# A change to a kernel

A Trainium2 kernel in raw Bass. Each change is traced through the code before it is run; then its result is given, and at the end why.

## The inputs

From the reference program:

~~~python
D_MODEL = 1024
BATCH = 1
SEQ = 256
DEPTH = 1
DEC_BATCH = 8
DEC_SEQ = 4
PAST_LEN = 2048
PAGE_SIZE = 128
D_MIX = D_MODEL
D_RET = D_MIX // 2
D_MOBA = D_MIX - D_RET
RET_HEADS = 4
RET_DK = D_RET // RET_HEADS
RET_DV = D_RET // RET_HEADS
RET_CHUNK = 128
MOBA_HEADS = 8
MOBA_HD = D_MOBA // MOBA_HEADS
MOBA_BLOCK = 256
MOBA_TOPK = 3
MOBA_Q_BLOCK = 64
N_EXPERTS = 32
TOP_K = 4
D_FF = D_MODEL
SWIGLU_LIMIT = 7.0
SWIGLU_ALPHA = 1.702
ROPE_BASE = 10000.0
EPS = 1e-5
D_IN = 4 * D_RET + 3 * D_MOBA
SPLIT_POINTS = (D_RET, 2 * D_RET, 3 * D_RET, 4 * D_RET, 4 * D_RET + D_MOBA, 4 * D_RET + 2 * D_MOBA)
NEG = -1e30
kernel_name = 'hymba_retention_moba_moe_step'
_drawn_inputs = setup_inputs
def setup_inputs(seed: int = 0) -> dict:
    key = jax.random.key(seed)
    ks = jax.random.split(key, 18)
    f32 = jnp.float32
    n_pages = PAST_LEN // PAGE_SIZE
    n_used = DEC_BATCH * n_pages
    n_phys = n_used + n_used // 4
    def nrm(k, shape, s):
        return jax.random.normal(k, shape, f32) * s
    return {
        'x_prompt': nrm(ks[0], (BATCH, SEQ, D_MODEL), 1.0),
        'x_sample': nrm(ks[1], (DEC_BATCH, DEC_SEQ, D_MODEL), 1.0),
        'cache_k': nrm(ks[2], (DEPTH, n_phys, PAGE_SIZE, MOBA_HEADS, MOBA_HD), 1.0),
        'cache_v': nrm(ks[3], (DEPTH, n_phys, PAGE_SIZE, MOBA_HEADS, MOBA_HD), 1.0),
        'state_ret': nrm(ks[4], (DEPTH, DEC_BATCH, RET_HEADS, RET_DK, RET_DV), 0.3),
        'page_table': jax.random.permutation(ks[5], n_phys)[:n_used].reshape(DEC_BATCH, n_pages).astype(jnp.int32),
        'norm1_g': 1.0 + nrm(ks[6], (DEPTH, D_MODEL), 0.02),
        'w_in': nrm(ks[7], (DEPTH, D_MODEL, D_IN), D_MODEL ** -0.5),
        'ret_norm_g': 1.0 + nrm(ks[8], (DEPTH, D_RET), 0.02),
        'w_out': nrm(ks[9], (DEPTH, D_MIX, D_MODEL), D_MIX ** -0.5),
        'norm2_g': 1.0 + nrm(ks[10], (DEPTH, D_MODEL), 0.02),
        'router_w': nrm(ks[11], (DEPTH, D_MODEL, N_EXPERTS), D_MODEL ** -0.5),
        'router_b': nrm(ks[12], (DEPTH, N_EXPERTS), 0.01),
        'w_gate_up': nrm(ks[13], (DEPTH, N_EXPERTS, D_MODEL, 2 * D_FF), D_MODEL ** -0.5),
        'b_gate_up': nrm(ks[14], (DEPTH, N_EXPERTS, 2 * D_FF), 0.01),
        'w_down': nrm(ks[15], (DEPTH, N_EXPERTS, D_FF, D_MODEL), D_FF ** -0.5),
        'b_down': nrm(ks[16], (DEPTH, N_EXPERTS, D_MODEL), 0.01),
        'final_norm_g': 1.0 + nrm(ks[17], (D_MODEL,), 0.02),
    }
def setup_inputs(seed=0):
    import zlib
    import numpy as np
    out = dict(_drawn_inputs(seed))
    spreads = {}
    factors = {'b_gate_up': 8.0, 'b_down': 8.0, 'final_norm_g': 2.853}
    for name, (base, spread) in spreads.items():
        noise = np.random.default_rng([zlib.crc32(name.encode()), seed]).standard_normal(out[name].shape)
        drawn = base * np.exp(spread * noise) if base else spread * noise
        out[name] = __import__('jax').numpy.asarray(drawn.astype(out[name].dtype))
    for name, factor in factors.items():
        out[name] = (out[name] * factor).astype(out[name].dtype)
    return out
~~~

## The kernel

This version passes the check below. Parts that the changes do not touch are left out, as marked.

~~~python
from contextlib import ExitStack
import numpy as np
import concourse.bass as bass
from concourse import mybir
F32 = mybir.dt.float32
I32 = mybir.dt.int32
U32 = mybir.dt.uint32
ALU = mybir.AluOpType
ACT = mybir.ActivationFunctionType
AXX = mybir.AxisListType.X
P = 128
D = 1024
# ... lines 13 to 16 left out
PAGES = 16
TILES = 3
TOK = LP + NS
COLS = (P, P, NS)
E = 32
F2 = 2048
SLOTS = 64
PAIRS = E // 2
ROUNDS = -(-TOK // SLOTS)
EXTRA = 18
RING = 9
WSLOT = 4096
PLACE = (7, 0, 6, 4, 5, 3, 1, 2)
PARTS = 6
TAIL_BANKS = ((3, 4), (6, 7))
LAST_PAIR = (0, 1, 2, 3, 6, 7, 8, 9, 4, 5, 10, 11)
BIG = 1.0e4
NEG = -1.0e30
EPS = 1e-5
RH = 4
MH = 8
SCALE = 64 ** -0.5
KSCALE = 128 ** -0.5
# ... lines 40 to 42 left out
FIRST_XT = (3, 4)
# ... lines 44 to 47 left out
def shape_constants():
# ... lines 49 to 71 left out
    seq, step = np.arange(NS) // 4, np.arange(NS) % 4
    same = seq[:, None] == seq[None, :]
# ... lines 74 to 91 left out
    put("seq_mask", (seq[:, None] == np.arange(SEQS)[None]) * 1.0)
# ... lines 93 to 129 left out
def build_kernel(nc, t, table, outs):
    with ExitStack() as ctx:
# ... lines 132 to 136 left out
        arena = ctx.enter_context(nc.sbuf_tensor("arena", [P, WORDS], F32))
        psum = ctx.enter_context(nc.psum_tensor("psum", [P, 8, 512], F32))
# ... lines 139 to 147 left out
        DN = 16384
# ... lines 149 to 154 left out
        z_rg = at(DN + 3072, TILES, 512)
# ... lines 156 to 158 left out
        KV = DN + 8192
        C0 = KV + 8192
# ... lines 161 to 169 left out
        stat = at(cur, 64); cur += 64
        LT = cur
        own_s = at(cur, 2, NS); cur += 2 * NS
        sm = at(cur, 2, 64); cur += 128
        pm = at(cur, 64); cur += 64
        page_all = at(cur, SEQS * PAGES).bitcast(I32)
        cur += SEQS * PAGES
# ... lines 177 to 183 stand in the diff
        k_raw = at(KV, 4, 4 * 512)
        HT = cur; cur += 2304
        h_t = at(HT, KC, TOK)
        Z = cur; cur += 4608
        z = at(Z, 3, TILES, 512)
        rot_q = at(Z, TILES, RH, P)
        rot_k = at(Z + TILES * 512, TILES, RH, P)
        ret_o, sig_g = rot_q, rot_k
        k_dec = at(Z + 2 * TILES * 512, TILES, RH, P)
        mv_s = at(cur, 512); cur += 512
        SR = cur; cur += 4096
        s_raw = at(SR, 2, PAGES * P)
# ... lines 196 to 213 left out
        def o_raw(g):
            return at(SR + 2048 * g, 4, 512)
# ... lines 216 to 218 left out
        SLOT_AT = [WSLOT * place for place in PLACE] + [Q]
# ... lines 220 to 274 left out
        before = at(RW + 154, 2, 64)
# ... lines 276 to 297 left out
        cv = t["cache_v"][0].rearrange("n (b r) h d -> (n b) (r h d)", r=8)
        n_phys = cv.shape[0] // 16
# ... lines 300 to 306 left out
        v_in = [sem(f"v_in{i}") for i in range(3)]
        k_in = [sem(f"k_in{i}") for i in range(4)]
        v_rows_ready = sem("v_rows_ready")
        k_rows_ready, k_trans, k_scored = map(sem, ("k_rows_ready", "k_trans", "k_scored"))
# ... lines 311 to 313 left out
        a_full, a_empty, d_full, d_empty = map(sem, ("a_full", "a_empty", "d_full", "d_empty"))
# ... lines 315 to 320 left out
        v_used = sem("v_used")
        o_evac = [sem(f"o_evac{i}") for i in range(2)]
# ... lines 323 to 350 left out
        mark = {}
        block = ctx.enter_context(nc.Block())
        def wait_all(engine, marks):
            for semaphore, value in marks:
                engine.wait_ge(semaphore, value)
        def extra_pairs(engine):
            engine.wait_ge(over_ready, 1)
# ... lines 358 to 364 stand in the diff
            A = Ring((0, 1), a_full, a_empty)
            V = Ring((2, 3), d_full, d_empty)
            mm, tr = nc.tensor.matmul, nc.tensor.transpose
            def transposes(ring, blocks, rows=P):
                ring.wait_empty(pe)
                b = ring.bank()
# ... lines 371 to 402 left out
            pe.wait_ge(a_empty, n_x)
            pe.wait_ge(d_empty, V.n)
            def sample_part(b):
                if b == 0:
                    pe.wait_ge(win_in[0], 16)
                w = win[:, b % 3]
                A.wait_empty(pe)
                for k in range(KC):
                    for j in range(4):
                        last = mm(psum[NS * j:NS * (j + 1), A.bank(), 0:P],
                                  h_t[:, k, LP:TOK], w[:, k, j * P:(j + 1) * P],
                                  start=k == 0, stop=k == KC - 1)
                return A.filled(last)
            def k_unit(u):
                g, n = u // PAGES, u % PAGES
                bank = (4, 6)[u // 4 % 2]
                pe.wait_ge(k_trans, u + 1)
                if u == 0:
                    pe.wait_ge(qk_ready, 1)
                if u % 4 == 0 and u >= 8:
                    pe.wait_ge(s_evac, u // 4 - 1)
                kt = kt_sb[:, u % 2, :].rearrange("p (e t) -> p e t", e=16)
                for x in range(4):
                    for c in range(4):
                        last = mm(psum[NS * c:NS * (c + 1), bank, P * (n % 4):P * (n % 4 + 1)],
# ... lines 428 to 430 left out
            def prompt_part(b, tile, amid=None):
                units = UNITS_IN[2 * b + tile]
                first = sum(UNITS_IN[0:2 * b + tile])
                if tile == 0 and b:
                    pe.wait_ge(win_in[b % 3], 16 * (b // 3 + 1))
                w = win[:, b % 3]
                A.wait_empty(pe)
                bank = A.bank()
                for k in range(KC):
                    last = mm(psum[:, bank, :], h_t[:, k, tile * P:(tile + 1) * P],
                              w[:, k, :], start=k == 0, stop=k == KC - 1)
                    if k == KC - 1:
                        n = A.filled(last)
                    else:
                        place_loop(2)
                    for u in range(first + units * k // KC, first + units * (k + 1) // KC):
                        k_unit(u)
                    if k == 3 and amid is not None:
                        value_set(amid)
                return n
# ... lines 451 to 455 left out
            mark["q_sample"] = (a_full, sample_part(0), q_bank)
            prompt_part(0, 0)
            mq = prompt_part(0, 1)
            mark["block0"] = (a_full, A.n)
            prompt_part(1, 0)
            prompt_part(1, 1)
            mk = sample_part(1)
            mark["block1"] = (a_full, A.n)
            mark["z1"] = [(a_empty, mk)]
            pe.wait_ge(a_empty, mq)
            slot_transposes(0)
            prompt_part(2, 0)
            pe.wait_ge(a_empty, mk)
            mkt = slot_transposes(1)
            prompt_part(2, 1)
            pe.wait_ge(q_own_ready, 1)
            pe.wait_ge(a_empty, mkt[2])
# ... lines 473 to 476 left out
            last.then_inc(own_full, 1)
            mv = sample_part(2)
            mark["block2"] = (a_full, A.n)
            mark["z2"] = [(a_empty, mv)]
            prompt_part(3, 0)
            prompt_part(3, 1)
# ... lines 483 to 493 stand in the diff
                half, r0 = part // 2, 4 * (part % 2)
                n = transposes(A, [s_raw[:, g, 1024 * half + r:1024 * (half + 1):8] for r in range(r0, r0 + 4)])
                pt_done[g, half] = n
            pt_done, own_done, summed = {}, {}, {}
            def own_transposes(g):
                pe.wait_ge(own_probs, g + 1)
                V.wait_empty(pe)
                tr(psum[0:NS, V.bank(), 0:P], own_s[:, g, :], ident)
                pe.wait_ge(o_recip, g + 1)
                for s in range(4):
                    last = mm(psum[NS * s:NS * (s + 1), V.bank(), P:P + 1], ident[:, s::4], sm[:, g, 50:51],
                              start=True, stop=True)
                own_done[g] = V.filled(last)
# ... lines 507 to 515 stand in the diff
                if s == 0:
                    pe.wait_ge(a_empty, pt_done[g, half])
                pe.wait_ge(v_in[n % 3], 16 * (n // 3 + 1))
                pt = pt_sb(g, half)
                for r in range(8):
                    j = r % 4
                    last = mm(psum[NS * j:NS * (j + 1), bank, :], pt[:, r, s::4], v_raw(n)[:, r, :],
                              start=half == 0 and r < 4, stop=half == 1 and r >= 4, skip_group_check=True)
                last.then_inc(v_used, 1)
            def sum_groups(g):
                pe.wait_ge(o_evac[0], 2 * g + 2)
                pe.wait_ge(o_evac[1], 2 * g + 2)
# ... lines 528 to 533 left out
                for s in range(4):
                    last = mm(psum[NS * s:NS * (s + 1), V.bank(), :], const("expert"), o_raw(g)[:, s, :],
                              start=False, stop=True, skip_group_check=True)
                summed[g] = V.filled(last)
                mark[f"sum{g}"] = (d_full, summed[g])
                mark[f"o_norm{g}"] = (d_empty, summed[g])
            def o_transposes(g):
# ... lines 541 to 555 stand in the diff
                    r = 64 * (h % 2)
                    tile, w = (0, P) if u < 2 else (1, LP)
                    last = mm(psum[:, V.bank(), n * w:(n + 1) * w],
# ... lines 559 to 582 stand in the diff
                ring.wait_empty(pe)
                b = ring.bank()
                for c in range(2):
                    for u in range(2):
                        h = 2 * (2 * half + c) + u
                        o = psum[64 * u:64 * (u + 1), b, c * LP:(c + 1) * LP]
                        n0, n1 = HEADS0.index(h), 8 + 2 * HEADS1.index(h)
                        mm(o[:, 0:P], z[:, 2, 0, 64 * h:64 * (h + 1)], pt_prompt[:, n0, :],
                           start=True, stop=True)
                        mm(o[:, P:LP], z[:, 2, 0, 64 * h:64 * (h + 1)], pt_prompt[:, n1, :],
                           start=True, stop=False)
                        last = mm(o[:, P:LP], z[:, 2, 1, 64 * h:64 * (h + 1)],
# ... lines 595 to 601 stand in the diff
            sum_groups(0)
            pe.wait_ge(rot_done, 2)
            rt = []
            for src, sample_ring in ((rot_q, A), (rot_k, V)):
                for tile, ring in ((0, A), (1, V), (2, sample_ring)):
                    r = COLS[tile]
                    rt.append((ring, transposes(ring, [src[0:r, tile, c, :] for c in range(4)], r)))
            p_transposes(1, 2)
            p_transposes(1, 3)
            o_transposes(0)
            value_set(8)
# ... lines 613 to 616 left out
            value_set(9)
# ... lines 618 to 629 left out
            for tile, ring in ((0, A), (1, V)):
# ... lines 631 to 635 left out
                if tile == 0:
                    n_st1 = n
                    mark["st1"] = (a_empty, n)
            value_set(10)
# ... lines 640 to 645 left out
            def output_sample(half):
# ... lines 647 to 652 left out
                mark[f"w_out_s{half}"] = (a_empty, A.filled(last))
            def retention_output(tile):
# ... lines 655 to 662 left out
                mark["ret_out"] = (a_empty, A.filled(last))
# ... lines 664 to 677 left out
            pe.wait_ge(a_empty, n_st1)
            retention_output(0)
            retention_output(1)
            value_set(11)
# ... lines 682 to 693 left out
            value_set(12)
# ... lines 695 to 697 left out
            value_set(13)
            sample_state(2)
            value_set(14)
            pe.wait_ge(o_evac[0], 4)
            pe.wait_ge(win_in[2], 16 * 3)
            output_part(0, 1, 6, attention)
            value_set(15)
# ... lines 705 to 732 left out
            pe.wait_ge(a_empty, A.n)
# ... lines 734 to 746 left out
            pe.wait_ge(a_empty, n_2)
# ... lines 748 to 755 left out
            pe.wait_ge(a_empty, A.n)
# ... lines 757 to 786 left out
            def gather(n, kk, first=False):
                pe.wait_ge(sel_ready, n + 1)
                home, at_col = (FIRST_XT, 0) if first and kk else ((6, 7), 2 * P * kk)
                for m in range(2):
                    for bank in range(2):
                        cols = slice(512 * bank + 256 * kk + m, 512 * bank + 256 * (kk + 1), 2)
                        o = psum[:, home[bank], at_col + P * m:at_col + P * (m + 1)]
# ... lines 794 to 796 left out
                    for bank in range(2):
                        cols = slice(512 * bank + 256 * kk + m, 512 * bank + 256 * (kk + 1), 2)
                        o = psum[:, home[bank], at_col + P * m:at_col + P * (m + 1)]
# ... lines 800 to 804 left out
                elif first:
# ... lines 806 to 976 left out
            def in_turn(i, half):
                return lambda part: ((12 * half + part) % RING, i * 64 + 16 * ((12 * half + part) // RING + 1))
            def in_extra(n):
                return lambda part: (part % RING, n * 32 + (16 * (part // RING) - 144)) if part % RING < 3 else \
                    (part, n * 16 + 96)
# ... lines 982 to 1001 left out
        def _(act):
            A = Ring((0, 1), a_full, a_empty)
# ... lines 1004 to 1008 left out
            def copy(out, in_, scale=1.0):
                return nc.scalar.activation(out, in_, ACT.Copy, scale=scale)
            def evacuate(out, rows=P, width=512):
                A.wait_full(act)
                A.emptied(copy(out, psum[0:rows, A.bank(), 0:width]))
            def evacuate_sample(out):
                A.wait_full(act)
                for j in range(4):
                    ins = copy(out[:, P * j:P * (j + 1)], psum[NS * j:NS * (j + 1), A.bank(), 0:P])
                A.emptied(ins)
            def evacuate_scaled(dst, w, tile, chunks, gains):
                A.wait_full(act)
                for n, k in enumerate(chunks):
                    ins = copy(dst[:, k, tile * P:tile * P + w],
                               psum[:, A.bank(), n * w:(n + 1) * w], scale=gains[:, k:k + 1])
                A.emptied(ins)
            def evacuate_t(dst, tile):
                w = COLS[tile]
                A.wait_full(act)
                A.emptied(copy(dst[:, 0:4, tile * P:tile * P + w],
# ... lines 1029 to 1042 left out
            copy(x_sb[0:NS, 2, :], x_sb[0:NS, 2, :], scale=stat[0:NS, 8:9]).then_inc(x_scaled, 1)
# ... lines 1044 to 1047 left out
            square(0)
            square(1)
            square_root(slice(0, 2))
            act.wait_ge(x_rstd, 2)
            act.wait_ge(zeroed, 2)
            def evacuate_block(dst, tile=0):
                A.wait_full(act)
                A.emptied(copy(dst[:, tile, :], psum[:, A.bank(), :], scale=stat[:, 6 + tile:7 + tile]))
            def evacuate_scores(n):
                act.wait_ge(k_scored, 4 * n + 4)
                copy(s_raw[:, n // 4, 512 * (n % 4):512 * (n % 4 + 1)], psum[:, (4, 6)[n % 2], :])\
                    .then_inc(s_evac, 1)
            def probabilities(g):
                act.wait_ge(soft_bias, g + 1)
                for b in range(8):
                    s = s_raw[:, g, 256 * b:256 * (b + 1)]
                    ins = nc.scalar.activation(s, s, ACT.Exp, bias=sm[:, g, 24 + b:25 + b],
                                               scale=SCALE, accum_out=sm[:, g, 40 + b:41 + b])
                ins.then_inc(probs_ready, 1)
                nc.scalar.activation(own_s[:, g, :], own_s[:, g, :], ACT.Exp,
                                     bias=sm[:, g, 32:33], scale=SCALE,
                                     accum_out=sm[:, g, 48:49]).then_inc(own_probs, 1)
            def evacuate_pt(g, part):
                half = part // 2
                if g == 1 and part == 0:
                    act.wait_ge(rot_done, 2)
                if g == 1 and part == 2:
                    act.wait_ge(v_used, 7)
# ... lines 1076 to 1082 stand in the diff
            evacuate_block(z[:, 0], 1)
            evacuate_scores(0)
            evacuate_block(z[:, 1])
            evacuate_scores(1)
            evacuate_block(z[:, 1], 1)
            evacuate_scores(2)
# ... lines 1089 to 1092 left out
            act.wait_ge(a_empty, A.n)
            act.wait_ge(qk_zero, 2)
            for u in range(2):
                for g in range(2):
                    dst = q_own[64 * u:64 * (u + 1), g, :, 16 * u:16 * (u + 1)]
                    src = mq_t[64 * u:64 * (u + 1), :, LP + 16 * g:LP + 16 * (g + 1)]
                    ins = copy(dst.rearrange("p c (i s) -> p c s i", i=4), src.rearrange("p c (s i) -> p c s i", s=4))
            ins.then_inc(q_own_ready, 1)
            evacuate_block(z[:, 2])
# ... lines 1102 to 1104 left out
            evacuate_block(z[:, 2], 1)
            evacuate_scores(3)
            evacuate_sample(z[0:NS, 2, 2, :])
            act.wait_ge(a_empty, A.n)
            copy(mv_s[0:NS, :], z[0:NS, 2, 2, :]).then_inc(mvs_ready, 1)
            evacuate_block(z[:, 0])
            evacuate_scores(4)
# ... lines 1112 to 1129 stand in the diff
                                           bias=pm[:, 16 + b:17 + b], scale=SCALE,
                                           accum_out=pm[:, 32 + b:33 + b])
            for h in range(MH):
                s = s_prompt[:, 8 + 2 * h:10 + 2 * h, :]
# ... lines 1134 to 1149 stand in the diff
            evacuate_t(rq_t, 2)
            evacuate_t(rk_t, 0)
            evacuate_pt(1, 2)
            evacuate_pt(1, 3)
            evacuate(qd_t.rearrange("p h t -> p (h t)"))
            evacuate_sequence(4)
            evacuate(st1.rearrange("p h t -> p (h t)"))
# ... lines 1157 to 1162 left out
            nc.scalar.activation(sig_g, z_rg.rearrange("p t (h d) -> p t h d", h=RH),
# ... lines 1164 to 1167 left out
            evacuate_sequence(6)
# ... lines 1169 to 1176 left out
            def scaled(n, tile):
                act.wait_ge(y_rstd, n + 1)
                copy(hn[:, tile, :], y[:, tile, :], scale=stat[:, 15 + tile:16 + tile])\
                    .then_inc(hn_ready, 1)
            def turned(tile, k0, chunks):
                w = COLS[tile]
                A.wait_full(act)
                A.emptied(copy(h2_t[:, k0:k0 + chunks, H2[tile]:H2[tile] + w],
# ... lines 1185 to 1194 left out
            copy(lg_t[:, 0:P + NS], psum[:, 4, P:2 * P + NS]).then_inc(lg_copied, 1)
# ... lines 1196 to 1198 left out
            copy(hn[NS:2 * NS, 2, :], hn[0:NS, 2, :]).then_inc(hn_copied, 1)
# ... lines 1200 to 1210 left out
            def gathered(n, chunks=range(KC)):
                act.wait_ge(xt_full, n + 1)
                for k in chunks:
                    ins = copy(xt[:, k, :], psum[:, 6 + k // 4, P * (k % 4):P * (k % 4 + 1)],
                               scale=gain[:, 20 + 4 * (k % 2) + k // 2:21 + 4 * (k % 2) + k // 2])
                ins.then_inc(xt_ready, 1)
            def pair(n, ahead):
                for e in range(2):
# ... lines 1219 to 1221 left out
                    copy(at_sb.rearrange("p q t -> p (q t)"), psum[:, 5, :]).then_inc(at_ready, 1)
                    if e == 0:
                        act.wait_ge(sgt_full, n + 2)
                        copy(sgt, psum[:, 7, 0:TILES * P]).then_inc(sgt_ready, 1)
                    elif ahead:
                        gathered(n + 1)
                    act.wait_ge(w_used, n * 12 + PARTS * (e + 1))
                    for g in range(2):
                        ins = copy(out2[64 * e:64 * (e + 1), 512 * g:512 * (g + 1)],
                                   psum[64 * g:64 * (g + 1), 2, :])
                    ins.then_inc(out_ready, 1)
            def last_pair(n):
                for e in range(2):
# ... lines 1235 to 1237 left out
                    copy((at_last if e else at_sb).rearrange("p q t -> p (q t)"), psum[:, 5, :]).then_inc(at_ready, 1)
                    if e == 0:
                        act.wait_ge(sgt_full, n + 2)
                        copy(sgt, psum[:, 0, 0:TILES * P]).then_inc(sgt_ready, 1)
                nc.scalar.activation(stat[:, 63:64], stat[:, 9:10], ACT.Sqrt, scale=1.0 / D, bias=const("eps"))
                act.wait_ge(w_used, n * 12 + 10)
                copy(out2[0:64, 0:512], psum[0:64, 2, :])
                copy(out2[0:64, 512:1024], psum[64:128, 2, :]).then_inc(out_ready, 1)
                act.wait_ge(w_used, n * 12 + 12)
                copy(out2[64:128, 0:512], psum[0:64, 1, :]).then_inc(out_ready, 1)
            def gathered_first():
                act.wait_ge(xt_first, 1)
                for k in range(4):
# ... lines 1251 to 1253 left out
                    ins = copy(xt[:, k, :], psum[:, (6, FIRST_XT[0])[k // 2], P * (k % 2):P * (k % 2 + 1)],
# ... lines 1255 to 1281 left out
        def _(dve):
# ... lines 1283 to 1311 left out
            for s in range(4):
                part = slice(32 * s, 32 * (s + 1))
                ins = v.tensor_scalar(k_rows[part].rearrange("p (g n) -> p g n", g=2),
                                      page_all[part].rearrange("p (g s n) -> p s g n", g=2, s=4)[:, s],
                                      32.0, const("lane")[part, 0:1], ALU.mult, ALU.add)
# ... lines 1317 to 1326 left out
            def k_transposes(first, last):
                for u in range(first, last):
                    dve.wait_ge(k_in[u % 4], 16 * (u // 4 + 1))
                    if u >= 2:
                        dve.wait_ge(k_scored, u - 1)
                    v.transpose(kt_sb[:, u % 2, :].rearrange("p (e b r) -> p r e b", e=16, b=32),
                                k_raw[:, u % 4, :]).then_inc(k_trans, 1)
            k_transposes(0, 1)
# ... lines 1335 to 1341 left out
            link(v.reduce_sum(v_first, v_pages, axis=AXX))
            v.tensor_scalar(v_rows, v_first, const("lane")[:, 1:2], None, ALU.add).then_inc(v_rows_ready, 1)
# ... lines 1344 to 1351 left out
            def choose(g):
                dve.wait_ge(s_evac, 4 * (g + 1))
                s = s_raw[:, g, :].rearrange("p (b t) -> p b t", b=8)
                w = sm[:, g, :]
                gate, peak, bias = w[:, 0:8], w[:, 8:16], w[:, 24:32]
                v.reduce_sum(gate, s, axis=AXX)
                link(v.reduce_max(peak, s, axis=AXX))
                other = gate.unsqueeze(1).broadcast_to([P, 8, 8])
                this = gate.unsqueeze(2).broadcast_to([P, 8, 8])
                gt, eq = cmp[:, 0], cmp[:, 1]
                v.tensor_tensor(gt, other, this, ALU.is_gt)
                link(v.tensor_tensor(eq, other, this, ALU.is_equal))
                link(v.tensor_tensor(eq, eq, const("before8").rearrange("p (j i) -> p j i", j=8), ALU.mult))
                link(v.tensor_tensor(gt, gt, eq, ALU.add))
                link(v.reduce_sum(w[:, 16:24], gt, axis=AXX))
                link(v.tensor_scalar(bias, w[:, 16:24], 2.5, NEG, ALU.is_gt, ALU.mult))
                link(v.tensor_tensor(peak, peak, bias, ALU.add))
                v.reduce_max(w[:, 34:35], peak, axis=AXX)
                link(v.reduce_max(w[:, 35:36], own_s[:, g, :], axis=AXX))
                link(v.reduce_max(w[:, 33:34], w[:, 34:36], axis=AXX))
                link(v.tensor_scalar(w[:, 32:33], w[:, 33:34], -SCALE, None, ALU.mult))
# ... lines 1373 to 1379 stand in the diff
            def heads_to_mix(g):
                V.wait_full(dve)
                ps = psum[:, V.bank(), :].rearrange("p (c s h i) -> p c s h i", c=4, s=4, h=MH)
                for c in range(4):
                    for u in range(2):
                        dst = mix_t[64 * u:64 * (u + 1), 4 + c, LP + 16 * g:LP + 16 * (g + 1)]
# ... lines 1386 to 1388 left out
            def own_reciprocal(g):
                dve.wait_ge(own_probs, g + 1)
                w = sm[:, g, :]
                link(v.reduce_sum(w[:, 49:50], w[:, 40:49], axis=AXX))
                v.reciprocal(w[:, 50:51], w[:, 49:50]).then_inc(o_recip, 1)
            def evacuate_own(g):
                w = sm[:, g, :]
# ... lines 1396 to 1409 stand in the diff
                for semaphore, value in waits:
                    dve.wait_ge(semaphore, value)
                x1, x2 = w[:, :, :, 0:64], w[:, :, :, 64:128]
                v.tensor_tensor(turn_1, x1, sin, ALU.mult)
                link(v.tensor_tensor(turn_2, x2, sin, ALU.mult))
                v.tensor_tensor(x1, x1, cos, ALU.mult)
                link(v.tensor_tensor(x2, x2, cos, ALU.mult))
# ... lines 1417 to 1423 stand in the diff
            for u in range(6):
                V.wait_full(dve)
                if u < 2:
                    ins = v.tensor_tensor(s_prompt[:, 4 * u:4 * u + 4, :],
                                          psum[:, V.bank(), :].rearrange("p (b t) -> p b t", b=4),
                                          causal.unsqueeze(1).broadcast_to([P, 4, P]), ALU.add)
                else:
                    h = 2 * (u - 2)
                    dst = s_prompt[:, 8 + 2 * h:12 + 2 * h, :].rearrange("p (h b) t -> p h b t", h=2)
                    src = psum[:, V.bank(), :].rearrange("p (h b t) -> p h b t", h=2, b=2)
                    v.tensor_copy(dst[:, :, 0, :], src[:, :, 0, :])
# ... lines 1435 to 1445 stand in the diff
                            ALU.mult).then_inc(qdec_ready, 1)
            dve.wait_ge(p_exp, 1)
            link(v.reciprocal(pm[:, 48:64], pm[:, 32:48]))
            v.tensor_tensor(s_prompt[:, 0:8, :], s_prompt[:, 0:8, :],
                            pm[:, 48:56].unsqueeze(2).broadcast_to([P, 8, P]), ALU.mult)
# ... lines 1451 to 1458 stand in the diff
            V.emptied(v.tensor_copy(mix_t[:, 6:8, 0:LP],
                                    psum[:, V.bank(), :].rearrange("p (c w) -> p c w", c=2)))
            evacuate_sequence(3)
            own_reciprocal(1)
            evacuate_own(1)
            normalise(0)
# ... lines 1465 to 1468 left out
            v.tensor_tensor(k_dec, rot_k, kd.unsqueeze(3).broadcast_to([P, TILES, RH, P]),
# ... lines 1470 to 1503 left out
            link(v.reduce_sum(red, ro, axis=AXX))
# ... lines 1505 to 1507 left out
            link(v.reduce_sum(stat[:, 24:36], tm, axis=AXX))
            dve.sem_inc(var_ready, 1)
            evacuate_sequence(5)
# ... lines 1511 to 1513 left out
            zg = z_rg.rearrange("p t (h d) -> p (t h) d", h=RH)
# ... lines 1515 to 1523 left out
            evacuate_sequence(7)
# ... lines 1525 to 1554 left out
            def one_hot(n, slots, first, gated):
                dst = selg if gated else sel
                wide = [P, TILES, 2, SLOTS]
                r = rankm[:, :, bass.ds(first, 2)].unsqueeze(3).broadcast_to(wide)
# ... lines 1559 to 1564 left out
                w = gates[:, :, bass.ds(first, 2)].unsqueeze(3).broadcast_to(wide)
# ... lines 1566 to 1569 left out
            for n, tile in enumerate((0, 2, 1)):
# ... lines 1571 to 1587 left out
                ins = v.reduce_sum(picked[:, tile, :], hot[:, tile].rearrange("p k e -> p e k"), axis=AXX)
# ... lines 1589 to 1610 left out
            link(v.reduce_sum(stat[:, 56:59], top_w, axis=AXX))
# ... lines 1612 to 1616 left out
            link(v.reduce_sum(gates[:, :, 0:E], hotw.rearrange("p t k e -> p t e k"), axis=AXX))
# ... lines 1618 to 1620 left out
            link(v.reduce_max(pair_n, tot, axis=AXX))
# ... lines 1622 to 1625 left out
            link(v.reduce_sum(n_over_f, flat, axis=AXX))
            v.tensor_copy(n_over_i, n_over_f).then_inc(over_ready, 1)
            def choose_bias(first):
                v.tensor_copy(esel[0:2 * E], const("expert")[0:2 * E, bass.ds(first, 2)].unsqueeze(2)
                              .broadcast_to([2 * E, 2, SLOTS]))\
                    .then_inc(esel_ready, 1)
            def pair(n, ahead, gates_of_both_first=False):
                for e in range(2):
# ... lines 1634 to 1650 left out
                    elif ahead:
# ... lines 1652 to 1700 left out
            with dve.If(more > 0):
# ... lines 1702 to 1714 left out
                for m, what in enumerate((pair_of[0:1, :], r1)):
# ... lines 1716 to 1720 left out
                    link(v.reduce_sum(work_f[0:1, m, :], w1, axis=AXX))
# ... lines 1722 to 1724 left out
                with dve.Fori(PAIRS, more + PAIRS) as n:
                    first = dve.value_load(work_i[0:1, 0, bass.ds(n - PAIRS, 1)], min_val=0, max_val=E - 2)
                    row = dve.value_load(work_i[0:1, 1, bass.ds(n - PAIRS, 1)], min_val=SLOTS,
                                         max_val=(ROUNDS - 1) * SLOTS)
                    slots = iota[:, bass.ds(row, SLOTS)]
# ... lines 1730 to 1748 left out
        def _(pool):
            g_ = nc.gpsimd
            chain = [0]
            def link(ins):
                chain[0] += 1
                ins.then_inc(pool_step, 1)
                pool.wait_ge(pool_step, chain[0])
            link(g_.memset(stat, 0.0))
            pool.sem_inc(zeroed, 1)
            link(g_.memset(z[:, :, 2, :], 0.0))
# ... lines 1759 to 1781 stand in the diff
                g_.tensor_tensor(v_blk[0:NS],
# ... lines 1783 to 1791 stand in the diff
                v_set(n)
            pool.wait_ge(tables_in, 16)
            wait_all(pool, mark["z5"])
            pool.wait_ge(*mark["sc"])
            v_block(0)
            v_set(12)
            v_set(13)
            v_block(1)
            v_set(14)
            v_set(15)
# ... lines 1802 to 1824 left out
        def _(sp):
# ... lines 1826 to 1863 left out
            def load_part(e, part, slot):
                if part < 4:
                    src = w_gu[e] if isinstance(e, int) else w_gu[bass.ds(e, 1)].rearrange("a d f -> (a d) f")
                    src, dst = src[256 * part:256 * (part + 1), :], gate_slot[slot]
                else:
                    src = w_dn[e] if isinstance(e, int) else w_dn[bass.ds(e, 1)].rearrange("a d f -> (a d) f")
                    src, dst = src[512 * (part - 4):512 * (part - 3), :], down_slot[slot]
# ... lines 1871 to 1879 left out
            sp.wait_ge(v_used, V_SETS - 2)
            load_turn(0)
            sp.wait_ge(v_used, V_SETS - 1)
            load_turn(1)
            sp.wait_ge(v_used, V_SETS)
# ... lines 1885 to 1912 left out
            with sp.Fori(0, TURNS) as i:
                for u in range(TURN):
                    part = RING + u
                    sp.wait_ge(w_used, i * TURN + (u + 1))
                    load_part(i * 6 + part // PARTS, part % PARTS, part % RING)
            for part in range(RING + TURNS * TURN, E * PARTS):
                sp.wait_ge(w_used, part - RING + 1)
                in_pair = part - 2 * PARTS * (PAIRS - 1)
                if in_pair < 0:
                    load_turn(part)
                elif in_pair == 2 * PARTS - 1:
                    src = w_dn[E - 1][512:1024, :].rearrange("(p m) n -> p m n", p=P)
                    sp.dma_start(down_slot[part % RING][:, 0:2], src[:, 0:2]).then_inc(half_in, 16)
                    sp.dma_start(down_slot[part % RING][:, 2:4], src[:, 2:4]).then_inc(wt_in[part % RING], 16)
                else:
                    load_part(E - 2 + LAST_PAIR[in_pair] // PARTS, LAST_PAIR[in_pair] % PARTS, part % RING)
            sp.dma_start(f_gain, t["final_norm_g"].partition_broadcast(P)).then_inc(fg_in, 16)
            more = extra_pairs(sp)
            with sp.If(more > 0):
                sp.wait_ge(work_ready, 1)
                with sp.Fori(PAIRS, more + PAIRS) as n:
                    e = sp.value_load(work_i[0:1, 0, bass.ds(n - PAIRS, 1)], min_val=0, max_val=E - 2)
                    for part in range(2 * PARTS):
                        sp.wait_ge(w_used, n * 12 + max(0, part - RING + 1))
                        load_part(e + part // PARTS, part % PARTS, part % RING)
# ... lines 1938 to 1970 left out
~~~

## The check

Each version is built for the chip and then run in the instruction-level simulator with its race detector on. The run must end, and the outputs must be finite and agree with the reference within bounds. A version can fail by a data race, a semaphore race, a deadlock, NaN or inf, wrong values, a read of memory that it has not written, or a refusal by the build. The simulator fills memory that was never written with NaN and refuses most reads of bytes that still belong to an earlier tile.

## Change 1, to the kernel above

~~~diff
--- before.py
+++ after.py
@@ -177,7 +177,7 @@
         v_rows = at(cur, 2 * SEQS).bitcast(U32); cur += 2 * SEQS
         cmp = at(cur, 2, 8, 8); cur += 128
         def v_raw(n):
-            home = KV + 4096 * (n % 3) if n % 3 < 2 else 12288 if n < 6 else 0
+            home = KV + 4096 * (n % 3 - 1) if n % 3 else 12288 if n < 9 else 0
             return at(home, 8, 512)
         def v_flat(n):
             return v_raw(n).rearrange("p r d -> p (r d)")
@@ -358,7 +358,7 @@
             return engine.value_load(n_over_i[0:1, 0:1], min_val=0, max_val=EXTRA)
         K_UNITS = 2 * PAGES
         V_SETS = PAGES
-        UNITS_IN = (3, 3, 3, 3, 3, 4, 3, 3, 4, 3, 0, 0, 0, 0)
+        UNITS_IN = (3, 3, 3, 3, 3, 3, 3, 3, 3, 2, 2, 1, 0, 0)
         assert sum(UNITS_IN) == K_UNITS
         @block.tensor
         def _(pe):
@@ -483,11 +483,6 @@
             n_rq = sample_part(3)
             mark["block3"] = (a_full, A.n)
             mark["z3"] = [(a_empty, n_rq)]
-            prompt_part(4, 0)
-            prompt_part(4, 1)
-            n_rk = sample_part(4)
-            mark["block4"] = (a_full, A.n)
-            mark["z4"] = [(a_empty, n_rk)]
             def p_transposes(g, part):
                 if part == 0:
                     pe.wait_ge(probs_ready, g + 1)
@@ -507,9 +502,9 @@
             def value_set(n):
                 seq, half = n // 2, n % 2
                 g, s = seq // 4, seq % 4
-                bank = 6 + seq % 2
+                bank = 7 - seq % 2
                 if half == 0:
-                    if seq == 0:
+                    if seq == 1:
                         pe.wait_ge(s_evac, 8)
                     elif seq >= 2:
                         pe.wait_ge(o_evac[seq % 2], seq // 2)
@@ -541,15 +536,23 @@
                 pe.wait_ge(d_empty, summed[g])
                 n = transposes(V, [o_sb[g][:, c * P:(c + 1) * P] for c in range(4)])
                 mark[f"o_t{g}"] = (d_full, n)
+            prompt_part(4, 0)
+            p_transposes(0, 0)
+            p_transposes(0, 1)
+            prompt_part(4, 1)
+            n_rk = sample_part(4)
+            mark["block4"] = (a_full, A.n)
+            mark["z4"] = [(a_empty, n_rk)]
+            value_set(0)
             prompt_part(5, 0)
             prompt_part(5, 1)
             n_rv = sample_part(5)
             mark["block5"] = (a_full, A.n)
             mark["z5"] = [(a_empty, n_rv)]
-            p_transposes(0, 0)
-            p_transposes(0, 1)
+            p_transposes(0, 2)
+            p_transposes(0, 3)
             own_transposes(0)
-            for u in range(6):
+            def prompt_scores(u):
                 V.wait_empty(pe)
                 heads = HEADS0[4 * u:4 * u + 4] if u < 2 else HEADS1[2 * (u - 2):2 * (u - 2) + 2]
                 for n, h in enumerate(heads):
@@ -559,24 +562,26 @@
                               mq_t[r:r + 64, h // 2, tile * P:(tile + 1) * P],
                               mk_t[r:r + 64, h // 2, 0:w], start=True, stop=True)
                 V.filled(last)
-                if u == 1:
-                    p_transposes(0, 2)
-                    p_transposes(0, 3)
-                elif u == 3:
-                    value_set(0)
+            prompt_scores(0)
             value_set(1)
-            prompt_part(6, 0, 2)
-            value_set(3)
-            prompt_part(6, 1, 4)
+            prompt_scores(1)
+            prompt_scores(2)
+            value_set(2)
+            prompt_scores(3)
+            prompt_part(6, 0, 3)
+            prompt_scores(4)
+            prompt_scores(5)
+            value_set(4)
+            prompt_part(6, 1, 5)
             n_rg = sample_part(6)
             mark["block6"] = (a_full, A.n)
             mark["z6"] = [(a_empty, n_rg)]
-            value_set(5)
+            value_set(6)
             pe.wait_ge(p_probs, 1)
             for u in range(6):
                 n = transposes(V if u % 2 else A, [s_prompt[:, 4 * u + j, :] for j in range(4)])
             mark["prompt_t"] = [(A.full, A.n), (V.full, V.n)]
-            value_set(6)
+            value_set(7)
             pe.wait_ge(a_empty, A.n)
             pe.wait_ge(d_empty, V.n)
             for half, ring in ((0, A), (1, V)):
@@ -595,7 +600,6 @@
                                   pt_prompt[:, n1 + 1, :], start=False, stop=True)
                 ring.filled(last)
             mark["prompt_o"] = [(A.full, A.n), (V.full, V.n)]
-            value_set(7)
             p_transposes(1, 0)
             p_transposes(1, 1)
             own_transposes(1)
@@ -1076,7 +1080,7 @@
                 evacuate(pt_sb(g, half)[:, 4 * (part % 2):4 * (part % 2) + 4, :].rearrange("p r t -> p (r t)"))
             def evacuate_sequence(seq):
                 act.wait_ge(v_used, 2 * seq + 2)
-                copy(o_raw(seq // 4)[:, seq % 4, :], psum[:, 6 + seq % 2, :]).then_inc(o_evac[seq % 2], 1)
+                copy(o_raw(seq // 4)[:, seq % 4, :], psum[:, 7 - seq % 2, :]).then_inc(o_evac[seq % 2], 1)
             act.wait_ge(qt_ready, 1)
             evacuate_sample(z[0:NS, 0, 2, :])
             evacuate_block(z[:, 0])
@@ -1112,18 +1116,23 @@
             evacuate_block(z[:, 0], 1)
             evacuate_scores(5)
             evacuate_sample(z[0:NS, 0, 2, :])
+            probabilities(0)
             act.wait_ge(mk_stored, 32)
             evacuate_block(z[:, 1])
+            evacuate_pt(0, 0)
+            evacuate_pt(0, 1)
+            evacuate_block(z[:, 1], 1)
             evacuate_scores(6)
-            evacuate_block(z[:, 1], 1)
-            evacuate_scores(7)
             evacuate_sample(z[0:NS, 1, 2, :])
             evacuate_block(z_rv)
-            probabilities(0)
             evacuate_block(z_rv, 1)
+            evacuate_scores(7)
             evacuate_sample(z_rv[0:NS, 2, :])
-            for part in range(4):
-                evacuate_pt(0, part)
+            evacuate_pt(0, 2)
+            evacuate_pt(0, 3)
+            probabilities(1)
+            evacuate_sequence(0)
+            evacuate_block(z_rg)
             act.wait_ge(p_bias, 1)
             for b in range(MH):
                 ins = nc.scalar.activation(s_prompt[:, b, :], s_prompt[:, b, :], ACT.Exp,
@@ -1134,16 +1143,13 @@
                 ins = nc.scalar.activation(s, s, ACT.Exp, bias=pm[:, 24 + h:25 + h], scale=SCALE,
                                            accum_out=pm[:, 40 + h:41 + h])
             ins.then_inc(p_exp, 1)
-            evacuate_sequence(0)
-            evacuate_block(z_rg)
+            evacuate_sequence(2)
             evacuate_block(z_rg, 1)
             evacuate_sample(z_rg[0:NS, 2, :])
-            evacuate_sequence(2)
             for u in range(0, 6, 2):
                 evacuate(pt_prompt[:, 4 * u:4 * u + 4, :].rearrange("p b t -> p (b t)"))
             A.wait_full(act)
             A.emptied(copy(mix_t[:, 4:6, 0:LP], psum[:, A.bank(), :].rearrange("p (c w) -> p c w", c=2)))
-            probabilities(1)
             evacuate_pt(1, 0)
             evacuate_pt(1, 1)
             evacuate_t(rq_t, 0)
@@ -1373,7 +1379,7 @@
                 v.tensor_scalar(bias, bias, w[:, 32:33], None, ALU.add).then_inc(soft_bias, 1)
             def evacuate_sequence(seq):
                 dve.wait_ge(v_used, 2 * seq + 2)
-                v.tensor_copy(o_raw(seq // 4)[:, seq % 4, :], psum[:, 6 + seq % 2, :]).then_inc(o_evac[seq % 2], 1)
+                v.tensor_copy(o_raw(seq // 4)[:, seq % 4, :], psum[:, 7 - seq % 2, :]).then_inc(o_evac[seq % 2], 1)
             def normalise(g):
                 V.wait_full(dve)
                 V.emptied(v.tensor_scalar(o_sb[g], psum[:, V.bank(), :], sm[:, g, 51:52], None, ALU.mult))
@@ -1396,14 +1402,16 @@
                 V.wait_full(dve)
                 v.tensor_copy(w[:, 51:52], psum[:, V.bank(), P:P + 1])
                 V.emptied(v.tensor_copy(pt_own[0:NS, g, :], psum[0:NS, V.bank(), 0:P]))
-            k_transposes(1, 20)
+            k_transposes(1, 19)
             dve.wait_ge(own_full, 1)
             dve.wait_ge(tables_in, 16)
             v.tensor_tensor(own_s.rearrange("p g t -> p (g t)"), psum[:, 5, 0:2 * NS],
                             const("own_mask"), ALU.add).then_inc(own_ready, 1)
-            k_transposes(20, K_UNITS)
+            k_transposes(19, 22)
             dve.wait_ge(own_ready, 1)
             choose(0)
+            k_transposes(22, K_UNITS)
+            choose(1)
             cos, sin = (const(n).rearrange("p (t f) -> p t f", t=TILES).unsqueeze(2)
                         .broadcast_to([P, TILES, RH, 64]) for n in ("cos", "sin"))
             def rotate(w, waits):
@@ -1417,7 +1425,6 @@
                 v.tensor_tensor(x1, x1, turn_2, ALU.subtract)
                 link(v.tensor_tensor(x2, x2, turn_1, ALU.add))
                 dve.sem_inc(rot_done, 1)
-            rotate(rot_q, mark["z3"])
             own_reciprocal(0)
             evacuate_own(0)
             causal = const("causal")
@@ -1435,11 +1442,13 @@
                     ins = v.tensor_tensor(dst[:, :, 1, :], src[:, :, 1, :],
                                           causal.unsqueeze(1).broadcast_to([P, 2, P]), ALU.add)
                 n = V.emptied(ins)
+                if u == 3:
+                    evacuate_sequence(1)
+                    rotate(rot_q, mark["z3"])
             dve.wait_ge(d_empty, n)
             v.reduce_max(pm[:, 0:8], s_prompt[:, 0:8, :], axis=AXX)
             link(v.reduce_max(pm[:, 8:16], s_prompt[:, 8:24, :].rearrange("p (h b) t -> p h (b t)", h=8), axis=AXX))
             v.tensor_scalar(pm[:, 16:32], pm[:, 0:16], -SCALE, None, ALU.mult).then_inc(p_bias, 1)
-            rotate(rot_k, mark["z4"])
             qd = const("q_dec").rearrange("p (t h) -> p t h", t=TILES)
             kd = const("k_dec").rearrange("p (t h) -> p t h", t=TILES)
             v.tensor_tensor(q_dec, rot_q[:, 1:3], qd[:, 1:3].unsqueeze(3).broadcast_to([P, 2, RH, P]),
@@ -1451,8 +1460,7 @@
             s1 = s_prompt[:, 8:24, :].rearrange("p (h b) t -> p h (b t)", h=8)
             v.tensor_tensor(s1, s1, pm[:, 56:64].unsqueeze(2).broadcast_to([P, 8, LP]), ALU.mult)\
                 .then_inc(p_probs, 1)
-            choose(1)
-            evacuate_sequence(1)
+            rotate(rot_k, mark["z4"])
             for u in range(1, 6, 2):
                 evacuate(pt_prompt[:, 4 * u:4 * u + 4, :].rearrange("p b t -> p (b t)"))
             V.wait_full(dve)
@@ -1759,23 +1767,24 @@
             pool.sem_inc(zeroed, 1)
             g_.memset(qk.rearrange("p a b c -> p (a b c)"), 0.0).then_inc(qk_zero, 1)
             g_.memset(q_own.rearrange("p a b c -> p (a b c)"), 0.0).then_inc(qk_zero, 1)
+            def v_set(n):
+                if n in (1, 2):
+                    pool.wait_ge(k_trans, K_UNITS - 4 + 2 * n)
+                elif n >= 3:
+                    pool.wait_ge(v_used, n - 2)
+                pool.indirect_dma_start(out=v_flat(n), out_offset=None, in_=cv,
+                                        in_offset=bass.IndirectOffsetOnAxis(ap=v_rows[:, n:n + 1], axis=0),
+                                        bounds_check=n_phys * 16 - 1).then_inc(v_in[n % 3], 16)
             pool.wait_ge(k_rows_ready, 1)
             for u in range(K_UNITS):
                 if u >= 4:
                     pool.wait_ge(k_trans, u - 3)
+                if u == 24:
+                    pool.wait_ge(v_rows_ready, 1)
+                    v_set(0)
                 pool.indirect_dma_start(out=k_raw[:, u % 4, :], out_offset=None, in_=ck,
                                         in_offset=bass.IndirectOffsetOnAxis(ap=k_rows[:, u:u + 1], axis=0),
                                         bounds_check=n_phys * 32 - 1).then_inc(k_in[u % 4], 16)
-            def v_set(n):
-                if n < 2:
-                    pool.wait_ge(k_trans, K_UNITS - 2 + 2 * n)
-                elif n > 2:
-                    pool.wait_ge(v_used, n - 2)
-                if n == 8:
-                    pool.wait_ge(*mark["block6"])
-                pool.indirect_dma_start(out=v_flat(n), out_offset=None, in_=cv,
-                                        in_offset=bass.IndirectOffsetOnAxis(ap=v_rows[:, n:n + 1], axis=0),
-                                        bounds_check=n_phys * 16 - 1).then_inc(v_in[n % 3], 16)
             def v_block(h):
                 if h:
                     pool.wait_ge(*mark[f"vblk{h - 1}"])
@@ -1783,9 +1792,9 @@
                                  z_rv[0:NS, 2, h * P:(h + 1) * P].unsqueeze(1).broadcast_to([NS, SEQS, P]),
                                  const("seq_mask")[0:NS].unsqueeze(2).broadcast_to([NS, SEQS, P]),
                                  ALU.mult).then_inc(vblk_ready, 1)
-            pool.wait_ge(v_rows_ready, 1)
-            for n in range(9):
+            for n in range(1, 9):
                 v_set(n)
+            pool.wait_ge(*mark["block6"])
             link(g_.memset(qdm_flat.rearrange("p a b -> p (a b)"), 0.0))
             pool.sem_inc(qdm_zero, 1)
             for n in range(9, 12):
~~~

### Trace

1. Hunks in order.
 - `v_raw`: homes rotate; residues 1 and 2 go to `KV` and `KV + 4096`, residue 0 to 12288 (n < 9) or 0.
 - `UNITS_IN`: K units are spread up to part (5,1).
 - PE: block 4 moves below the helper definitions; `p_transposes(0, ·)`, `value_set` and `prompt_scores` are interleaved anew (rings A and V, `v_used`).
 - `value_set` and both `evacuate_sequence`: bank becomes `7 - seq % 2`; seq 1, not 0, waits `s_evac` 8.
 - ACT: `probabilities`, `evacuate_pt`, `evacuate_scores`, `evacuate_sequence` are reordered.
 - DVE: `k_transposes` splits at 19 and 22; `choose(1)`, `rotate` and `evacuate_sequence(1)` move.
 - Pool: `v_set(0)` goes inside the K loop at u == 24; the set 1 and 2 waits change; the `block6` wait follows set 8.

2. `UNITS_IN` sums: nine parts of 3 give 27, then 2, 2, 1 give 29, 31, 32. The assert holds. Does any unit deadlock? Unit 23 is in (3,1) and needs `k_trans` 24, which DVE reaches after `choose(0)`. That needs `own_ready` and `s_evac` 4, both fed by blocks 2 and earlier. Unit 24 in (4,0) needs `s_evac` 5, and unit 28 in (4,1) needs 6. ACT runs `evacuate_scores(4)` and `(5)` before `probabilities(0)`. No cycle there.

3. Ring A order against ACT. PE fills (4,0), pt 0, pt 1, (4,1), sample 4, (5,0), (5,1), sample 5, pt 2, pt 3, (6,0), (6,1), sample 6. ACT drains `z[:, 1]`, pt 0, pt 1, `z[:, 1]` tile 1, sample, `z_rv`, `z_rv` 1, sample, pt 2, pt 3, `z_rg`, `z_rg` 1, sample. The orders match. `evacuate_scores(7)` needs units 28 to 31, the last in (5,1), and sits after the drain of (5,1), so it is fed.

4. Banks. Sets 0 and 1 (seq 0) use bank 7; K scores use banks 4 and 6. Could seq 1 in bank 6 meet the last scores, units 28 to 31? `value_set(2)` waits `s_evac` 8, which follows ACT's copy out of bank 6. Seq 2 in bank 7 waits `o_evac[0]` 1 and seq 3 waits `o_evac[1]` 1. The write-against-read order that the Trainium skill demands for PSUM, by bank and quadrant, is kept.

5. DVE and V. `choose(1)` waits `s_evac` 8 before `own_reciprocal(0)`, while PE in `own_transposes(0)` waits `o_recip`. PE has already filled everything that ACT needs for `evacuate_scores(7)`. At u == 3 DVE waits `v_used` 4, from `value_set(3)`, which runs inside `prompt_part(6, 0, 3)` before `prompt_scores(4)`. That closes the deadlock question on the printed lines.

6. First value loads. Set 0 lands at 12288, outside `k_raw` (24576 to 32767, since `KV` = 16384 + 8192). Set 1 takes words 24576 to 28671, K slots 0 and 1; their last users are units 28 and 29, and it waits `k_trans` 30. Set 2 takes 28672 to 32767, slots 2 and 3, and waits 32. Both counts are right. Set 3 reuses 12288 after `v_used` 1, set 4 reuses 24576 after `v_used` 2, and set 9 at 0 comes after `block6`. What else lives at 12288 while set 6 is still there is in lines left out.

7. Last value loads, by hand.
 - Set 12: residue 0, n ≥ 9, words 0 to 4095.
 - Set 13: residue 1, words 24576 to 28671.
 - Set 14: residue 2, 24576 + 4096 = 28672 to 32767.
 - Set 15: residue 0, words 0 to 4095.
 Under the old formula set 13 was at 28672, set 14 at 0 and set 15 at 24576.

8. Who takes those homes next? SP is untouched:
 `sp.wait_ge(v_used, V_SETS - 2)` then `load_turn(0)`;
 `sp.wait_ge(v_used, V_SETS - 1)` then `load_turn(1)`;
 `sp.wait_ge(v_used, V_SETS)` and so on.
 `SLOT_AT = [WSLOT * place for place in PLACE] + [Q]` with `PLACE = (7, 0, 6, ...)` puts slot 0 at 28672, slot 1 at 0 and slot 2 at 24576. The waits 14, 15, 16 fit the old homes exactly: set 13 ends at `v_used` 14 and frees 28672, set 14 at 15 frees 0, and set 15 at 16 frees 24576. This also confirms that `load_turn(i)` writes slot i, though its body is left out.

9. With the new homes, does `v_used` 14 free 28672? PE increments once per set in order, so 14 means that sets 0 to 13 are done. Set 14 occupies 28672 to 32767, and PE reads it in `value_set(14)`, after `value_set(13)` and `sample_state(2)`. SP may start the weight DMA into those words as soon as set 13 is done, while Pool's gather for set 14 may still be landing (it was released at `v_used` 12) and PE has yet to read it. `value_set(14)` waits only `v_in[2]`, which orders PE after the gather and not against SP.

10. Could another wait hold SP back? Before `load_turn(0)` the printed wait is 14, and the next, 15, comes after it. The Trainium skill's DMA page says that nothing orders DMAs across engines and that the completion semaphore is the ordering available. Pool's gather and SP's load on the same words therefore have none between them.

11. The second load repeats it. `load_turn(1)` goes to word 0 at `v_used` 15, while set 15 now sits at words 0 to 4095 and is read until 16. The third load, to 24576 at `v_used` 16, is safe, since set 13 is long done.

12. Weighing. The bank swap, ring orders, unit counts and early gathers close. The rotated homes leave SP's prefetch thresholds one set short for slots 0 and 1. Those are two pairs of unordered accesses to the same SBUF words, on every schedule and regardless of timing. Wrong values could follow, but the race detector should report the overlap first. The expected failure is a data race on the words from 28672, between the weight load and set 14.

Verdict before the run: it fails with a data race (chance of passing: 4 in 100).

### Result

The version failed with a data race.

~~~text
RaceCondition: Single-core race (core 0)
WRITE(arena) without proper synchronization with prior op WRITE(arena) that updates v_in2 to 80, but this WRITE only waited on v_in2 >= 64. Both are SDMA packets (numbered per (queue, engine) ring, over the whole run, in the order their producers registered them): prior is packets on SWDGE queue 0 (qPoolDynamic) engines 0,1,2,3,4,5,6,7,8,9,10,11,12,13,14,15 (#46 on engine 0); current is packets on HWDGE queue of SP (qSPDynamicHW) engines 0,1,2,3,4,5,6,7,8,9,10,11,12,13,14,15 (#26 on engine 0): different DMA queues, and nothing but a waited semaphore orders packets across queues. Remedy: wait t [cut]
Prior Instruction I-4489 :  PL DMACopy out=[dt.float32@arena_set+28672:[[53184, 128], [1, 4096]]] in=[dt.float32@cache_v_set:[[4096, 2560], [1, 4096]], dt.uint32@arena_set+34872:[[53184, 128], [1, 1]], R[Pool_val_2559_4487]] queue=qPoolDynamic mode=Copy oob_is_err=True cce_op=AluOpType.bypass single_packet=False ant_dge_precooked=False  update:S[v_in2]+=16
Current Instruction I-4564 :  SP DMACopy wait:S[v_used]>=14 out=[dt.float32@arena_set+28672:[[53184, 128], [1, 4096]]] in=[dt.float32@w_gate_up_set:[[4096, 128], [1, 4096]]] queue=qSPDynamicHW mode=Copy oob_is_err=True cce_op=AluOpType.bypass single_packet=False ant_dge_precooked=True  update:S[wt_in0]+=16
~~~

## Trying a fix

Step 9 found it: I-4489 is set 14 into word 28672, completing at v_in2 80; I-4564 is load_turn(0), released by v_used 14, hence covered only to v_in2 64. Step 11 gives the twin at word 0. The loads need v_used 15 and 16; later waits leave PLACE alone.

~~~diff
--- before.py
+++ after.py
@@ -1887,9 +1887,8 @@
             sp.wait_ge(*mark["sum0"])
             sp.dma_start(y[:, 0:2, :], x_p).then_inc(y_in, 16)
-            sp.wait_ge(v_used, V_SETS - 2)
+            sp.wait_ge(v_used, V_SETS - 1)
             load_turn(0)
-            sp.wait_ge(v_used, V_SETS - 1)
+            sp.wait_ge(v_used, V_SETS)
             load_turn(1)
-            sp.wait_ge(v_used, V_SETS)
             load_turn(2)
             sp.wait_ge(*mark["o_norm1"])
~~~

v_used 15 follows the gather and reads of set 14, and 16 those of set 15; load_turn(2) still inherits 16. SP already had to reach 16 for its third load, and the printed value sets need none of these expert weights, so a new deadlock is unlikely. The remaining risk is a second fault hidden by the first, such as another tenant of 12288 or 0 in left-out lines. The early part ran far enough to make that modest. Chance of passing: 85 in 100.

The patched version gave wrong values.

~~~text
output 0 (1, 256, 1024): relative error 4.926e-01 (under 2e-2 is asked for); farthest at (0, 61, 769): 5.602413654327393 for -8.526188850402832
output 1 (8, 4, 1024): relative error 1.029e-02 (under 2e-2 is asked for); farthest at (7, 2, 791): -2.096593141555786 for -1.7936933040618896
output 2 (1, 1, 256, 8, 64): relative error 2.229e-06 (under 2e-2 is asked for); farthest at (0, 0, 69, 2, 61): 3.6588375568389893 for 3.6588621139526367
output 3 (1, 1, 256, 8, 64): relative error 2.240e-06 (under 2e-2 is asked for); farthest at (0, 0, 4, 6, 22): -4.315410614013672 for -4.315436363220215
output 4 (1, 1, 4, 128, 128): relative error 4.477e-06 (under 2e-2 is asked for); farthest at (0, 0, 3, 66, 67): -2.4980309009552 for -2.4980661869049072
output 5 (1, 8, 4, 8, 64): relative error 2.778e-06 (under 2e-2 is asked for); farthest at (0, 6, 2, 2, 14): -3.8699960708618164 for -3.870020866394043
[cut]
~~~

### A second try, on top of the first

The run shows the first race gone and a fault it hid. Output 0 is wrong at 4.926e-01; output 1 passes, farthest off in sample 7. The swap puts seq 6 in bank 7 and seq 7 in bank 6. PE issues value_set(14), waits o_evac[0] 4 (seq 6 evacuated), runs output_part(0, 1, 6, attention), then value_set(15). Its third argument is likely the bank, so prompt output and the open seq 7 sums share bank 6. All are PE writes in program order and from one row tile, hence no race. A repair must free bank 6 by seq 6. sum_groups(0) waits for both o_evac counts at 2 before value_set(8), so both banks are empty there: restore the old parity from seq 4, in value_set and both evacuate_sequence functions.

~~~diff
--- before.py
+++ after.py
@@ -503,5 +503,5 @@
                 seq, half = n // 2, n % 2
                 g, s = seq // 4, seq % 4
-                bank = 7 - seq % 2
+                bank = 6 + (seq + (seq < 4)) % 2
                 if half == 0:
                     if seq == 1:
@@ -1081,5 +1081,5 @@
             def evacuate_sequence(seq):
                 act.wait_ge(v_used, 2 * seq + 2)
-                copy(o_raw(seq // 4)[:, seq % 4, :], psum[:, 7 - seq % 2, :]).then_inc(o_evac[seq % 2], 1)
+                copy(o_raw(seq // 4)[:, seq % 4, :], psum[:, 6 + (seq + (seq < 4)) % 2, :]).then_inc(o_evac[seq % 2], 1)
             act.wait_ge(qt_ready, 1)
             evacuate_sample(z[0:NS, 0, 2, :])
@@ -1380,5 +1380,5 @@
             def evacuate_sequence(seq):
                 dve.wait_ge(v_used, 2 * seq + 2)
-                v.tensor_copy(o_raw(seq // 4)[:, seq % 4, :], psum[:, 7 - seq % 2, :]).then_inc(o_evac[seq % 2], 1)
+                v.tensor_copy(o_raw(seq // 4)[:, seq % 4, :], psum[:, 6 + (seq + (seq < 4)) % 2, :]).then_inc(o_evac[seq % 2], 1)
             def normalise(g):
                 V.wait_full(dve)
~~~

Seqs 0 to 3 keep banks 7, 6, 7, 6, so early sets stay clear of the K scores; seqs 4 to 7 use 6, 7, 6, 7 as the left-out tail expects. Seqs 6 and 7 wait for seqs 4 and 5 in the same banks, and no wait count changes. The risk is that the bank reading of output_part is wrong or that another ordered overlap remains, but it explains both the prompt error and sample 7. Chance of passing: 91 in 100.

The patched version passed the check.

The pass, not run on a chip, bears out both cures: the printed waits now cover each home, and bank 6 is free of value sums at `output_part(0, 1, 6, attention)`. That `6` is a bank rested on left-out lines. The try's "must" is too strong: it holds only for a repair that leaves the tail alone, and writing that output to a bank that no open sum uses would also do. In this patch seq 6 uses bank 6, which is empty after `o_evac[0]` 4. The early swap stays; loads 0 and 1 each start a set later, though 24576 is free at 14.

## Why change 1 failed

First fault: with no barrier or drain between, the words of a buffer pass to a new DMA on another queue only after a waited count that covers their last gather and its reader. Before the change, the homes 28672, 0 and 24576 of sets 13 to 15 fell free in just the order in which SP loads slots 0, 1 and 2. After it, set 14 sat at 28672 and set 15 at 0, while loads 0 and 1 still waited for `v_used` 14 and 15, each one set too few. A chip could therefore mix values and weights in those words (not run).

Second fault: from the first matmul of a sum until its result is copied out, no other matmul may write its elements, and until its last matmul none may clear its written-bits. The Trainium skill's PSUM page says that a matmul with `first_mm` clears the written-bits of the whole bank in the quadrants it writes, with no error, and queue order on TensorE does not prevent that. Before the change, seq 6 was the last value sum in bank 6 and seq 7 stood in bank 7, so the wait for `o_evac[0]` at 4 was enough. After it, seq 7 was open in bank 6 when `output_part(0, 1, 6, attention)` wrote there, and `value_set(15)` then wrote over or added to the prompt's output. The body of `output_part` is left out, so this rests on the changed outputs and on the pass.

The trace in hindsight. The forecast of a data race was right, and by the real cause: steps 7 to 9 set the new homes of sets 13 to 15 against the SP waits and `PLACE`. It missed a second fault. Step 4 checked the bank swap only up to seq 3, and step 12 said that the swap closes; the tail, where `output_part(0, 1, 6, attention)` stands between `value_set(14)` and `value_set(15)`, was not compared with it.

One detail of step 9 is false: `value_set(14)` does not wait only `v_in[2]`, because at half 0 with seq 7 the printed lines also make it wait `o_evac[1]` for 3. That wait does not hold SP back either, so the conclusion stands. Step 8 inferred from a left-out body that `load_turn(0)` writes slot 0; the message confirms it. Step 6 left open what else uses 12288; the patched version keeps these homes and passes in the simulator.

The overlap in step 11 (load 1 against set 15 at word 0) follows from the printed waits and the inferred slot, but the message does not name it, and no run tested its wait alone.

To carry over. When a change rotates the buffers or banks that a sequence uses, list where the last few items now sit and compare each place with the count that its next owner waits for, even where that owner's code is not in the diff. Within TensorE, check also that no other matmul writes the elements of a sum between its first matmul and its copy out, or clears its written-bits (a `first_mm` in the same bank and quadrant) before its last matmul: the race detector need not report it.
